# Modulation-vector (adaLN shift and scale) projection of the opening phase: column-tiled fp32 matmuls in place of mixed fp32 and split fp32r

A Trainium2 kernel in Tile, reviewed for correctness before it was run.

## The reference

~~~python
import math
import jax, jax.numpy as jnp
from jax import lax
import numpy as np
D_MODEL = 1024
BATCH = 1
SEQ = 1024
DEPTH = 1
GRID_W = 64
CTX_LEN = 256
NA_HEADS = 8
NA_HEAD_DIM = 64
NA_WIN_H = 8
NA_WIN_W = 16
RET_HEADS = 4
RET_QK_DIM = 128
RET_V_DIM = 256
RET_CHUNK = 128
D_FF = int(math.ceil(8 * D_MODEL / 3 / 128)) * 128
CONV_W = 3
ROPE_BASE = 10000.0
EPS = 1e-6
NA_W = NA_HEADS * NA_HEAD_DIM
RET_QK_W = RET_HEADS * RET_QK_DIM
RET_V_W = RET_HEADS * RET_V_DIM
IN_SPLITS = [NA_W, NA_W, NA_W, RET_QK_W, RET_QK_W, RET_V_W, RET_V_W, D_MODEL, D_MODEL]
IN_COLS = sum(IN_SPLITS)
IN_OFFSETS = [int(o) for o in np.cumsum(IN_SPLITS)[:-1]]
kernel_name = "hybrid_natten_retention_convffn_dit"
def _rmsnorm(x, g):
    xf = x.astype(jnp.float32)
    y = xf * lax.rsqrt(jnp.mean(xf * xf, axis=-1, keepdims=True) + EPS)
    return y.astype(x.dtype) * g
def _modulate(h, shift, scale):
    return h * (1.0 + scale) + shift
def _heads(t, n_heads):
    b, n, _ = t.shape
    return t.reshape(b, n, n_heads, -1).transpose(0, 2, 1, 3)
def _merge_heads(t):
    b, h, n, d = t.shape
    return t.transpose(0, 2, 1, 3).reshape(b, n, h * d)
def _rope_axis(t, pos):
    nf = t.shape[-1] // 2
    inv = ROPE_BASE ** (-jnp.arange(nf, dtype=jnp.float32) / nf)
    ang = pos.astype(jnp.float32)[:, None] * inv[None, :]
    cos = jnp.cos(ang).astype(t.dtype)
    sin = jnp.sin(ang).astype(t.dtype)
    t1, t2 = t[..., :nf], t[..., nf:]
    return jnp.concatenate([t1 * cos - t2 * sin, t1 * sin + t2 * cos], axis=-1)
def _rope2d(t, rows, cols):
    half = t.shape[-1] // 2
    return jnp.concatenate([_rope_axis(t[..., :half], rows), _rope_axis(t[..., half:], cols)], axis=-1)
def _na_latent(q, k, v, kc, vc, rpb):
    b, h, n_rows, w, hd = q.shape
    kh = min(NA_WIN_H, n_rows)
    kw = NA_WIN_W
    cols = np.arange(w)
    c_start = np.clip(cols - kw // 2, 0, w - kw)
    cidx = c_start[:, None] + np.arange(kw)[None, :]
    dc = cidx - cols[:, None] + (NA_WIN_W - 1)
    qs = q * (hd ** -0.5)
    def row_block(r):
        r_start = jnp.clip(r - kh // 2, 0, n_rows - kh)
        kb = lax.dynamic_slice_in_dim(k, r_start, kh, axis=2)
        vb = lax.dynamic_slice_in_dim(v, r_start, kh, axis=2)
        k_win = kb[:, :, :, cidx]
        v_win = vb[:, :, :, cidx]
        q_row = lax.dynamic_index_in_dim(qs, r, axis=2, keepdims=False)
        dr = r_start + jnp.arange(kh) - r + (NA_WIN_H - 1)
        bias = rpb[:, dr[None, :, None], dc[:, None, :]]
        s_loc = jnp.einsum('bhqd,bhiqjd->bhqij', q_row, k_win) + bias[None]
        s_loc = s_loc.reshape(b, h, w, kh * kw)
        s_ctx = jnp.einsum('bhqd,bhcd->bhqc', q_row, kc)
        p = jax.nn.softmax(jnp.concatenate([s_loc, s_ctx], axis=-1).astype(jnp.float32), axis=-1).astype(v.dtype)
        p_loc = p[..., :kh * kw].reshape(b, h, w, kh, kw)
        p_ctx = p[..., kh * kw:]
        return (jnp.einsum('bhqij,bhiqjd->bhqd', p_loc, v_win)
                + jnp.einsum('bhqc,bhcd->bhqd', p_ctx, vc))
    out = lax.map(row_block, jnp.arange(n_rows))
    return out.transpose(1, 2, 0, 3, 4)
def _na_context(qc, kc, vc):
    s = jnp.einsum('bhqd,bhkd->bhqk', qc * (qc.shape[-1] ** -0.5), kc)
    p = jax.nn.softmax(s.astype(jnp.float32), axis=-1).astype(vc.dtype)
    return jnp.einsum('bhqk,bhkd->bhqd', p, vc)
def _ret_scan(q, k, v, log_g, s0, strict):
    b, h, n, dk = q.shape
    dv = v.shape[-1]
    L = RET_CHUNK
    nc = n // L
    lg = log_g.astype(jnp.float32)
    pos = jnp.arange(L, dtype=jnp.float32)
    diff = pos[:, None] - pos[None, :]
    keep = (diff > 0) if strict else (diff >= 0)
    dmat = jnp.where(keep[None], jnp.exp(lg[:, None, None] * jnp.maximum(diff, 0.0)[None]), 0.0).astype(q.dtype)
    xi = jnp.exp(lg[:, None] * (pos + 1.0)[None]).astype(q.dtype)[None, :, :, None]
    zeta = jnp.exp(lg[:, None] * (L - 1.0 - pos)[None]).astype(q.dtype)[None, :, :, None]
    g_chunk = jnp.exp(lg * L).astype(q.dtype)[None, :, None, None]
    def to_chunks(t):
        return t.reshape(b, h, nc, L, t.shape[-1]).transpose(2, 0, 1, 3, 4)
    def step(state, qkv):
        qc, kc, vc = qkv
        scores = jnp.einsum('bhld,bhmd->bhlm', qc, kc) * dmat
        out = (jnp.einsum('bhlm,bhmv->bhlv', scores, vc)
               + jnp.einsum('bhld,bhdv->bhlv', qc, state) * xi)
        state = g_chunk * state + jnp.einsum('bhmd,bhmv->bhdv', kc * zeta, vc)
        return state, out
    s_fin, outs = lax.scan(step, s0, (to_chunks(q), to_chunks(k), to_chunks(v)))
    return outs.transpose(1, 2, 0, 3, 4).reshape(b, h, n, dv), s_fin
def _bi_retention(q, k, v, lg_f, lg_b, s_f, s_b):
    o_f, sf = _ret_scan(q, k, v, lg_f, s_f, False)
    o_b, sb = _ret_scan(jnp.flip(q, 2), jnp.flip(k, 2), jnp.flip(v, 2), lg_b, s_b, True)
    return o_f + jnp.flip(o_b, 2), sf, sb
def _ret_output(o, g):
    of = o.astype(jnp.float32)
    mu = jnp.mean(of, axis=-1, keepdims=True)
    var = jnp.mean(jnp.square(of - mu), axis=-1, keepdims=True)
    on = ((of - mu) * lax.rsqrt(var + EPS)).astype(o.dtype)
    return _merge_heads(on) * jax.nn.silu(g)
def _merge(o_na, o_ret, gate_na, gate_ret, w_proj_na, w_proj_ret, w_out):
    merged = jax.nn.sigmoid(gate_na) * (o_na @ w_proj_na) + jax.nn.sigmoid(gate_ret) * (o_ret @ w_proj_ret)
    return merged @ w_out
def _conv_ffn(h, w_up, conv_w, conv_b, w_down):
    u = h @ w_up
    n = u.shape[1]
    pad = CONV_W // 2
    up = jnp.pad(u, ((0, 0), (pad, pad), (0, 0)))
    u = sum(up[:, i:i + n] * conv_w[i] for i in range(CONV_W)) + conv_b
    a, val = jnp.split(u, 2, axis=-1)
    return (jax.nn.silu(a) * val) @ w_down
def setup_inputs(seed: int = 0) -> dict:
    key = jax.random.key(seed)
    ks = jax.random.split(key, 20)
    def nrm(k, shape, s):
        return jax.random.normal(k, shape, jnp.float32) * s
    base_decay = jnp.asarray(np.log(1.0 - 2.0 ** (-5.0 - np.arange(RET_HEADS))), jnp.float32)
    return {
        "x": nrm(ks[0], (BATCH, SEQ, D_MODEL), 1.0),
        "c": nrm(ks[1], (BATCH, D_MODEL), 1.0),
        "ctx": nrm(ks[2], (BATCH, CTX_LEN, D_MODEL), 1.0),
        "c_ctx": nrm(ks[3], (D_MODEL,), 1.0),
        "w_ada": nrm(ks[4], (DEPTH, D_MODEL, 6 * D_MODEL), 0.5 * D_MODEL ** -0.5),
        "b_ada": nrm(ks[5], (DEPTH, 6 * D_MODEL), 0.01),
        "norm1_g": 1.0 + nrm(ks[6], (DEPTH, D_MODEL), 0.01),
        "w_in": nrm(ks[7], (DEPTH, D_MODEL, IN_COLS), D_MODEL ** -0.5),
        "na_rpb": nrm(ks[8], (DEPTH, NA_HEADS, 2 * NA_WIN_H - 1, 2 * NA_WIN_W - 1), 0.1),
        "ret_log_decay_fwd": base_decay[None] * (1.0 + nrm(ks[9], (DEPTH, RET_HEADS), 0.05)),
        "ret_log_decay_bwd": base_decay[None] * (1.0 + nrm(ks[10], (DEPTH, RET_HEADS), 0.05)),
        "w_proj_na": nrm(ks[11], (DEPTH, NA_W, D_MODEL), NA_W ** -0.5),
        "w_proj_ret": nrm(ks[12], (DEPTH, RET_V_W, D_MODEL), RET_V_W ** -0.5),
        "w_out": nrm(ks[13], (DEPTH, D_MODEL, D_MODEL), D_MODEL ** -0.5),
        "norm2_g": 1.0 + nrm(ks[14], (DEPTH, D_MODEL), 0.01),
        "w_up": nrm(ks[15], (DEPTH, D_MODEL, 2 * D_FF), D_MODEL ** -0.5),
        "conv_w": nrm(ks[16], (DEPTH, CONV_W, 2 * D_FF), CONV_W ** -0.5),
        "conv_b": nrm(ks[17], (DEPTH, 2 * D_FF), 0.01),
        "w_down": nrm(ks[18], (DEPTH, D_FF, D_MODEL), D_FF ** -0.5),
        "final_norm_g": 1.0 + nrm(ks[19], (D_MODEL,), 0.01),
    }
def reference(x, c, ctx, c_ctx, w_ada, b_ada, norm1_g, w_in, na_rpb, ret_log_decay_fwd,
              ret_log_decay_bwd, w_proj_na, w_proj_ret, w_out, norm2_g, w_up, conv_w, conv_b,
              w_down, final_norm_g):
    b, n, _ = x.shape
    n_rows = n // GRID_W
    t = jnp.arange(n)
    rows = t // GRID_W
    cols = t % GRID_W
    c_silu = jax.nn.silu(c)[:, None, :]
    cctx_silu = jax.nn.silu(c_ctx)[None, :]
    for l in range(DEPTH):
        last = l == DEPTH - 1
        sh1, sc1, g1, sh2, sc2, g2 = jnp.split(c_silu @ w_ada[l] + b_ada[l], 6, axis=-1)
        csh1, csc1, cg1, csh2, csc2, cg2 = jnp.split(cctx_silu @ w_ada[l] + b_ada[l], 6, axis=-1)
        hx = _modulate(_rmsnorm(x, norm1_g[l]), sh1, sc1)
        hc = _modulate(_rmsnorm(ctx, norm1_g[l]), csh1, csc1)
        (xq, xk, xv, xrq, xrk, xrv, xrg, xga, xgb) = jnp.split(hx @ w_in[l], IN_OFFSETS, axis=-1)
        (cq, ck, cv, crq, crk, crv, crg, cga, cgb) = jnp.split(hc @ w_in[l], IN_OFFSETS, axis=-1)
        kc_na, vc_na = _heads(ck, NA_HEADS), _heads(cv, NA_HEADS)
        grid = lambda tt: _heads(tt, NA_HEADS).reshape(b, NA_HEADS, n_rows, GRID_W, NA_HEAD_DIM)
        o_na = _na_latent(grid(xq), grid(xk), grid(xv), kc_na, vc_na, na_rpb[l])
        o_na = _merge_heads(o_na.reshape(b, NA_HEADS, n, NA_HEAD_DIM))
        rk_scale = RET_QK_DIM ** -0.5
        qc_r, kc_r, vc_r = _heads(crq, RET_HEADS), _heads(crk, RET_HEADS) * rk_scale, _heads(crv, RET_HEADS)
        s_zero = jnp.zeros((b, RET_HEADS, RET_QK_DIM, RET_V_DIM), x.dtype)
        o_ret_c, s_f, s_b = _bi_retention(qc_r, kc_r, vc_r, ret_log_decay_fwd[l], ret_log_decay_bwd[l], s_zero, s_zero)
        q_r = _rope2d(_heads(xrq, RET_HEADS), rows, cols)
        k_r = _rope2d(_heads(xrk, RET_HEADS), rows, cols) * rk_scale
        o_ret_x, _, _ = _bi_retention(q_r, k_r, _heads(xrv, RET_HEADS), ret_log_decay_fwd[l], ret_log_decay_bwd[l], s_f, s_b)
        o_ret = _ret_output(o_ret_x, xrg)
        x = x + g1 * _merge(o_na, o_ret, xga, xgb, w_proj_na[l], w_proj_ret[l], w_out[l])
        hx2 = _modulate(_rmsnorm(x, norm2_g[l]), sh2, sc2)
        x = x + g2 * _conv_ffn(hx2, w_up[l], conv_w[l], conv_b[l], w_down[l])
        if not last:
            o_na_c = _merge_heads(_na_context(_heads(cq, NA_HEADS), kc_na, vc_na))
            o_ret_c = _ret_output(o_ret_c, crg)
            ctx = ctx + cg1 * _merge(o_na_c, o_ret_c, cga, cgb, w_proj_na[l], w_proj_ret[l], w_out[l])
            hc2 = _modulate(_rmsnorm(ctx, norm2_g[l]), csh2, csc2)
            ctx = ctx + cg2 * _conv_ffn(hc2, w_up[l], conv_w[l], conv_b[l], w_down[l])
    return _rmsnorm(x, final_norm_g)
_drawn_inputs = setup_inputs
def setup_inputs(seed=0):
    import zlib
    import numpy as np
    out = dict(_drawn_inputs(seed))
    spreads = {}
    factors = {'b_ada': 5.403,
     'norm1_g': 8.0,
     'na_rpb': 8.0,
     'norm2_g': 8.0,
     'conv_b': 8.0,
     'final_norm_g': 5.673}
    for name, (base, spread) in spreads.items():
        noise = np.random.default_rng([zlib.crc32(name.encode()), seed]).standard_normal(out[name].shape)
        drawn = base * np.exp(spread * noise) if base else spread * noise
        out[name] = __import__('jax').numpy.asarray(drawn.astype(out[name].dtype))
    for name, factor in factors.items():
        out[name] = (out[name] * factor).astype(out[name].dtype)
    return out
~~~

## The kernel before

This version passed the check below.

Parts that the change does not touch are left out, as marked.

~~~python
from contextlib import nullcontext
import concourse.bass as bass
import concourse.tile as tile
from concourse import mybir
from concourse._compat import with_exitstack
from concourse.masks import make_identity
F32 = mybir.dt.float32
F32R = mybir.dt.float32r
AF = mybir.ActivationFunctionType
ALU = mybir.AluOpType
AX = mybir.AxisListType
PSUM = bass.MemoryType.PSUM
DRAM = bass.MemoryType.DRAM
P = 128
D = 1024
KB = D // P
T = 1024
NTB = T // P
C = 256
NCB = C // P
GW = 64
GR = T // GW
NJ = 8
NA_HEADS = 8
HD = 64
NPAIR = NA_HEADS // 2
RH = 4
DV = 256
FF = 2816
NF = FF // P
NPE = KB // 2
EPS = 1e-6
RKS = 128.0 ** -0.5
NEG = -1.0e30
@with_exitstack
def tile_hybrid_layer(ctx, tc: tile.TileContext, io, dbg=None):
    nc = tc.nc
    vec, act, pool, pe, sync = nc.vector, nc.scalar, nc.gpsimd, nc.tensor, nc.sync
    def sb(name, side, bufs=1):
        return tc.alloc_tile_pool(name=name, bufs=bufs, side=side, reuse_waits="tile")
    def ps(name, side, bufs=1):
        return tc.alloc_tile_pool(name=name, bufs=bufs, side=side, space=PSUM, reuse_waits="tile")
    dram = tc.alloc_tile_pool(name="dram", bufs=1, space=DRAM)
    d_ona = dram.tile([GR, NJ, 8, NPAIR * P], F32, name="d_ona")
    d_oret = dram.tile([RH * 2, P, T], F32, name="d_oret")
    d_x1 = dram.tile([T, D], F32, name="d_x1")
    d_ada = dram.tile([32, P], F32, name="d_ada")
    d_s = dram.tile([6, 4, P, 512], F32, name="d_s")
    d_g = dram.tile([8, 4, P, 512], F32, name="d_g")
    d_gate = dram.tile([2 * KB, 2, P, 512], F32, name="d_gate")
    d_pn = dram.tile([KB, 2, P, 512], F32, name="d_pn")
    d_orr = dram.tile([RH * 2, P, T], F32, name="d_orr")
    d_a = dram.tile([7, NF // 2, P, 512], F32, name="d_a")
    d_h = dram.tile([NTB // 2, P, KB, P], F32, name="d_h")
    d_t = dram.tile([4, NTB // 2, P, KB // 2, P], F32, name="d_t")
    d_w = dram.tile([NF // 2, 4, P, 512], F32, name="d_w")
    cpool = sb("const", "left")
    edge = sb("edge", "right")
    tick = cpool.tile([P, 16], F32, name="pad")[:, 0:1]
    ex = cpool.tile([P, 5], F32, name="ex")
    edge.tile([P, 24], F32, name="pad")
    def const(name, shape):
        t = cpool.tile(shape, F32, name=name)
        sync.dma_start(t, io[name])
        return t
    ident = cpool.tile([P, P], F32, name="ident")
    make_identity(nc, ident)
    mhalf = cpool.tile([P, NTB + NCB], F32, name="mhalf")
    pool.memset(mhalf, -0.5)
    col = cpool.tile([P, 48], F32, name="col")
    wpool = sb("wstream", "left")
    def split(hi, lo, src, lo_eng=None):
        act.copy(hi, src)
        (lo_eng or vec).tensor_tensor(lo, src, hi.bitcast(F32), ALU.subtract)
    def rawload(src, pin=lambda ins: ins):
        raw = wpool.tile([P, 512], F32, tag="raw", bufs=3, name="raw")
        pin(sync.dma_start(raw, src))
        return raw
    def wtile():
        return wpool.tile([P, 2, 512], F32R, tag="wc", bufs=6, name="wc")
# ... lines 81 to 85 left out
    def chain(out, wcs, hi, lo, step=24):
        n = 4 * len(wcs)
        for k in range(n):
# ... lines 89 to 91 left out
            xh, xl = hi(k), lo(k)
            pe.matmul(out, wh, xh, start=k == 0, stop=False)
            pe.matmul(out, wh, xl, start=False, stop=False)
            pe.matmul(out, wl, xh, start=False, stop=k == n - 1)
            if (k + 1) % step == 0 and k + 1 < n:
                yield
# ... lines 98 to 100 left out
    def mm3(out, ah, al, bh, bl, first, last):
        pe.matmul(out, ah, bh, start=first, stop=False)
        pe.matmul(out, ah, bl, start=False, stop=False)
        pe.matmul(out, al, bh, start=False, stop=last)
    def perm(ap, c):
        return ap.rearrange("p (j r c) -> p r j c", j=NJ, c=c)
# ... lines 107 to 109 left out
    hc = [hcpool.tile([P, KB, C], F32R, name="hc0"), {}]
# ... lines 111 to 118 left out
    csp = sb("cs", "right")
    s0 = sb("start", "right")
    p0 = ps("start_ps", "right")
    ssq = cpool.tile([P, NTB + NCB], F32, name="ssq")
    rstd = cpool.tile([P, NTB + NCB], F32, name="rstd")
    xs, xT = {}, {}
    def s_tile(tag, bufs, n=D):
        return s0.tile([P, n], F32, tag=tag, bufs=bufs, name=tag)
# ... lines 127 to 137 left out
    def low(grid, half, kb, dt):
        p, n = (hxpool, 512) if grid else (hcpool, C)
        return p.tile([P, n], dt, tag=f"low{half}{kb}", name="low")
    for kb in (*range(KB // 2, KB), *range(KB // 2)):
        for half in range(2):
            hx[0][kb, half] = hxpool.tile([P, 512], F32R, tag=f"high{half}{kb}", name="hx0")
# ... lines 144 to 146 left out
    def p_tile(tag):
        return p0.tile([P, 512], F32, tag=tag, bufs=2 if tag == "tp" else 3, name=tag)
    for tag in ("tp", "c0", "c1"):
        p_tile(tag)
    tps = {}
    def transp(tb, kbs, tags=None):
        grid, half, i = tb < NTB, tb // 4 % 2 if tb < NTB else 0, tb % 4 if tb < NTB else tb - NTB
        for n, kb in enumerate(kbs):
            if i == 0:
                tps[grid, half, kb] = p_tile(tags[n]) if grid else tps[grid, half, kb - 1][:, C:] if kb % 2 else p_tile(tags[n])
            pe.transpose(tps[grid, half, kb][:, i * P : (i + 1) * P], xs[tb][:, kb * P : (kb + 1) * P], ident)
    copy = {"act": act.copy, "vec": vec.tensor_copy}
    moved = set()
    def evac_t(grid, half, kb, eng):
        moved.add((grid, half, kb))
        x = xT[grid, kb, half]
        copy[eng](x, tps[grid, half, kb][:, : x.shape[-1]])
    def turned(grid, half, kb):
        x = xT[grid, kb, half]
# ... lines 166 to 171 left out
    def mod_v(grid, half, kb, v=None):
        modv[grid, half, kb] = s_tile("vh", 3, 512) if v is None else v
        vec.tensor_scalar(modv[grid, half, kb], turned(grid, half, kb), *(cx if grid else ca)[kb], ALU.mult, ALU.add)
    def mod_l(grid, half, kb):
        lo = low(grid, half, kb, F32R)
        h = hxp(0, kb, half * 512, 512) if grid else hcp(0, kb, 0, C)
        vec.tensor_tensor(lo, modv[grid, half, kb], h.bitcast(F32), ALU.subtract)
        (hx if grid else hc)[1][kb, half] = lo
    ccol = s0.tile([P, KB, 2], F32, name="ccol")
    cs2 = csp.tile([P, D], F32, name="cs")
    def load_cc():
        sync.dma_start(ccol, io["ccol"])
    def silu_cc():
        act.activation(ccol, ccol, AF.Silu)
    def load_bc():
        sync.dma_start(cs2, io["cvec"][0:1].to_broadcast([P, D]))
    def silu_bc():
        act.activation(cs2, cs2, AF.Silu)
    ag, agh, agl, arow, arow_s, acolT = {}, {}, {}, {}, {}, {}
    ccr = s0.tile([P, KB, 4], F32R, name="ccr")
    sel = s0.tile([4, 2], F32, name="sel")
    NEX = 2
    def load_ag(g, q):
        ag[g, q] = s_tile("x", 14)
        sync.dma_start(ag[g, q], io["w_ada1g"][g, q])
    def ag_hi(g, q):
        agh[g, q] = s0.tile([P, D], F32R, tag="ahl", bufs=6, name="agh")
        act.copy(agh[g, q], ag[g, q])
    def ag_lo(g, q):
        agl[g, q] = s0.tile([P, D], F32R, tag="ahl", bufs=6, name="agl")
        vec.tensor_tensor(agl[g, q], ag[g, q], agh[g, q].bitcast(F32), ALU.subtract)
    def split_cc():
        act.copy(ccr[:, :, 0:2], ccol)
        vec.tensor_tensor(ccr[:, :, 2:4], ccol, ccr[:, :, 0:2].bitcast(F32), ALU.subtract)
        vec.tensor_tensor(sel, ident[:4, 0:2], ident[:4, 2:4], ALU.add)
    def ag_mm(g, q):
        if q == 0:
            arow[g] = p_tile("tp")
        for e in range(2):
            k, es = 2 * q + e, slice(e * 512, e * 512 + 512)
            if g < NEX:
                pe.matmul(arow[g][:2], ccol[:, k], ag[g, q][:, es], start=k == 0, stop=k == KB - 1)
            else:
                pe.matmul(arow[g][:4], ccr[:, k], agh[g, q][:, es], start=k == 0, stop=False)
                pe.matmul(arow[g][:4], ccr[:, k], agl[g, q][:, es], start=False, stop=k == KB - 1)
    def ag_ev(g, eng):
        n = 2 if g < NEX else 4
        arow_s[g] = s0.tile([4, 512], F32, tag="arow", bufs=1, name="arow")[:n]
        copy[eng](arow_s[g], arow[g][:n])
    def ag_tr(g):
        acolT[g] = p_tile("tp")
        for n in range(4):
            o, a = acolT[g][:, 2 * n : 2 * n + 2], arow_s[g][:, n * P : n * P + P]
            if g < NEX:
                pe.transpose(o, a, ident[:2, :2])
            else:
                pe.matmul(o, a, sel, start=True, stop=True)
    def ag_fin(g):
        kbs = slice(2 * g, 2 * g + 2)
        t = acol[:, :, kbs].rearrange("p s k i -> p i k s")
        bb = cst["b"][:, 0:16].rearrange("p (i k) -> p i k", i=2)
        vec.tensor_tensor(t, acolT[g][:, 0:8].rearrange("p (i k s) -> p i k s", i=2, k=2), bb[:, :, kbs].unsqueeze(3).to_broadcast([P, 2, 2, 2]), ALU.add)
        vec.tensor_tensor(t[:, 1], t[:, 1], cst["g"][:, 0, kbs].unsqueeze(2).to_broadcast([P, 2, 2]), ALU.mult)
        for kb in (2 * g, 2 * g + 1):
            for s, c in enumerate((cx, ca)):
                c[kb] = (acol[:, s, kb, 1:2], acol[:, s, kb, 0:1])
    acol = cpool.tile([P, 2, KB, 2], F32, name="acol")
    first = [[wtile() for _ in range(2)] for _ in range(3)]
    cx, ca = {}, {}
    fraw = {}
# ... lines 242 to 244 left out
    def split_hi(half, t):
        act.copy(first[t][half][:, 0], fraw[half, t])
    def split_lo(half, t):
        vec.tensor_tensor(first[t][half][:, 1], fraw[half, t], first[t][half][:, 0].bitcast(F32), ALU.subtract)
# ... lines 249 to 261 left out
    def mm_tile():
        return pmm.tile([P, 512], F32, tag="mm", bufs=2, name="mm")
# ... lines 264 to 270 left out
    def gate_fill(p, tag, bufs, g, wg):
        db, br = g
        for half in range(2):
            m = mm_tile()
            yield from chain(m, wg, hxs(0, half), hxs(1, half), STEP)
            t = p.tile([P, 512], F32, tag=tag, bufs=bufs, name="gs")
            act.copy(t, m)
            act.dma_start(d_gate[db * 2 + br, half], t)
            if half:
                spilled[g] = True
            yield
    STEP = 3
    NA_FILL = 5
    RET_FILL = 3
    NK = T + C
# ... lines 286 to 292 left out
    def place_lows():
        for i in range(2):
            kls.append([na.tile([P, NK], F32R, name=f"kL{i}{h}") for h in range(2)])
            for h in range(2):
                b = slice(64 - h * 64, 128 - h * 64)
                pool.memset(kls[i][h][b].bitcast(F32), 0.0)
    class Pair:
        def __init__(self, pr):
            self.pr = pr
            self.qS = [na.tile([P, T], F32R, tag=f"qS{h}", bufs=2, name=f"qS{h}") for h in range(2)]
            self.kH = [na.tile([P, NK], F32R, tag=f"kH{h}", bufs=2, name=f"kH{h}") for h in range(2)]
            self.kL = kls[pr % 2]
            self.vT = na.tile([P, NK], F32, tag="vT", bufs=1, name="vT")
        def evac_hi(self, t, half, h, m):
            a, b = slice(h * 64, h * 64 + 64), slice(64 - h * 64, 128 - h * 64)
            if t == 0:
                act.activation(local(self.qS[h][a], half), flat8(m[a]), AF.Copy, scale=HD ** -0.5)
            elif t == 2:
                act.copy(self.vT[:, T:NK] if half == 2 else local(self.vT, half), m[:, :C] if half == 2 else flat8(m))
            elif half < 2:
                act.copy(local(self.kH[h][a], half), flat8(m[a]))
            else:
                k = self.kH[h]
                act.copy(k[a, T:NK], m[a, :C])
                sync.dma_start(k[b].bitcast(F32), k[a].bitcast(F32))
        def evac_lo(self, t, half, h, m):
            a, b = slice(h * 64, h * 64 + 64), slice(64 - h * 64, 128 - h * 64)
            q, k, kl = self.qS[h], self.kH[h].bitcast(F32), self.kL[h]
            if t == 0:
# ... lines 322 to 339 left out
        def values(self):
            self.V = na.tile([P, NJ + NCB, 2, 2, HD], F32R, tag="V", bufs=1, name="V")
            for g0, n in ((0, 4), (4, 4), (8, 2)):
                tp = pna.tile([P, 4, 2, HD], F32, tag="pt", bufs=2, name="vtp")
                for i in range(n):
                    pe.transpose(tp[:, i].rearrange("p a b -> p (a b)"), self.vT[:, (g0 + i) * P : (g0 + i + 1) * P], ident)
                hi = self.V[:, g0 : g0 + n, :, 0, :]
                act.copy(hi, tp[:, :n])
                vec.tensor_tensor(self.V[:, g0 : g0 + n, :, 1, :], tp[:, :n], hi.bitcast(F32), ALU.subtract)
        def load_bias(self):
            self.bias = []
            for h in range(2):
                t = na.tile([P, 896], F32, tag="bias", bufs=2, name="bias")
                sync.dma_start(t, io["na_bias"][self.pr * 2 + h])
                self.bias.append(t)
    class Unit:
# ... lines 356 to 362 left out
        def scores(self):
            j, nl, nt, k0, pair = self.j, self.nl, self.nt, self.g0 * P, self.pair
            boff = 0 if j == 0 else (640 if j == NJ - 1 else 256)
            sl = [pna.tile([P, 512], F32, tag="sl", bufs=2, name="sl") for _ in range(2)]
            sc = pna.tile([P, 2, 512], F32, tag="sc", bufs=1, name="sc")[:, :, :C]
            self.st = st = na.tile([P, 16], F32, tag="st", bufs=3, name="st")
            self.Pm = Pm = [na.tile([P, 640], F32, tag="P", bufs=2, name="P") for _ in range(2)]
            for h in range(2):
                q = pair.qS[h][:, j * P : (j + 1) * P]
                k, kl = pair.kH[h], pair.kL[h]
                pe.matmul(sl[h][:, :nl], q, k[:, k0 : k0 + nl], start=True, stop=False)
                pe.matmul(sl[h][:, :nl], q, kl[:, k0 : k0 + nl], start=False, stop=True)
                pe.matmul(sc[:, h], q, k[:, T:NK], start=True, stop=False)
                pe.matmul(sc[:, h], q, kl[:, T:NK], start=False, stop=True)
            for h in range(2):
                vec.tensor_tensor_reduce(out=Pm[h][:, :nl], in0=sl[h][:, :nl], in1=pair.bias[h][:, boff : boff + nl], op0=ALU.add, op1=ALU.max, scale=1.0, scalar=NEG, accum_out=st[:, h : h + 1])
# ... lines 379 to 386 left out
        def transp(self, part):
            if part == 0:
                self.PT = [na.tile([P, 5, 2, P], F32R, tag="PT", bufs=2, name="PT") for _ in range(2)]
                for h in range(2):
                    tp = pna.tile([P, 4, P], F32, tag="pt", bufs=2, name="ptp")
                    for c in range(4):
                        pe.transpose(tp[:, c], self.Pm[h][:, c * P : (c + 1) * P], ident)
                    PT = self.PT[h]
                    act.copy(PT[:, 0:4, 0], tp)
                    vec.tensor_tensor(PT[:, 0:4, 1], tp, PT[:, 0:4, 0].bitcast(F32), ALU.subtract)
            elif self.nch == 5:
                tp = pna.tile([P, 4, P], F32, tag="pt", bufs=2, name="ptp")
                for h in range(2):
                    pe.transpose(tp[:, h], self.Pm[h][:, 4 * P : 5 * P], ident)
                for h in range(2):
                    PT = self.PT[h]
                    act.copy(PT[:, 4, 0], tp[:, h])
                    vec.tensor_tensor(PT[:, 4, 1], tp[:, h], PT[:, 4, 0].bitcast(F32), ALU.subtract)
        def values(self):
            R = pna.tile([P, 2, 2 * P], F32, tag="pt", bufs=2, name="R")
            for h in range(2):
                for c in range(self.nch):
                    g = self.g0 + c if c < self.ng else NJ + c - self.ng
                    pe.matmul(R[:, h], self.pair.V[:, g, h].rearrange("p a b -> p (a b)"), self.PT[h][:, c].rearrange("p a b -> p (a b)"), start=c == 0, stop=c == self.nch - 1)
            self.rs = rs = na.tile([P, 2, P], F32, tag="rs", bufs=1, name="rs")
            act.copy(rs, R[:, :, P : 2 * P])
            vec.tensor_tensor(rs, R[:, :, 0:P], rs, ALU.add)
        def output(self):
            tq = pna.tile([P, 4, 2, HD], F32, tag="pt", bufs=2, name="tq")
            for h in range(2):
                pe.transpose(tq[:, h].rearrange("p a b -> p (a b)"), self.rs[:, h], ident)
            oq = na.tile([P, 2, HD], F32, tag="oq", bufs=2, name="oq")
            for h in range(2):
# ... lines 420 to 424 left out
    def ada_load():
        w = na.tile([P, D], F32, tag="aw", bufs=2, name="aw")
# ... lines 427 to 435 left out
    KH = KB // 2
    NH, PLAIN, PRE = NF // 2, 2, 6
# ... lines 438 to 468 left out
    dec = cpool.tile([P, RH, 6], F32, name="dec")
# ... lines 470 to 492 left out
    def next_hi(i):
        nxt[i] = place if i else wtile()
        act.copy(nxt[i][:, 0], nraw[i])
    def next_lo(i):
        vec.tensor_tensor(nxt[i][:, 1], nraw[i], nxt[i][:, 0].bitcast(F32), ALU.subtract)
# ... lines 498 to 506 left out
    def ctx_mm(t):
        m = mt[0, t, 2] = pna.tile([P, 512], F32, tag="pt", bufs=2, name="cm")
        mm_a(m[:, :C], first[t], hcs(0), hcs(1))
    ch = {}
    with tc.manual_schedule():
        load_ag(0, 0)
        load_cc()
        load_x(0)
        load_x(1)
        silu_cc()
        split_cc()
        square_x(0)
        rstd_x(0, 1)
        scale_x(0)
        ag_mm(0, 0)
        load_ag(0, 1)
        ag_mm(0, 1)
        transp(0, (2,), ("c0",))
        transp(0, (3,), ("c1",))
# ... lines 526 to 678 left out
        evac_t(True, 1, 3, "act")
        transp(7, (6,), ("tp",))
        evac_t(True, 1, 6, "act")
        load_ag(3, 0)
        load_ag(3, 1)
        split_hi(1, 1)
        first_mm(1, 0)
        mod_l(True, 1, 2)
        ag_hi(2, 0)
        mod_v(True, 1, 3)
        mod_h(True, 1, 3)
        ag_lo(2, 0)
        ag_hi(2, 1)
        mod_l(True, 1, 3)
        ag_lo(2, 1)
        first_mm(1, 1)
        ag_hi(2, 2)
        ag_lo(2, 2)
        load_ag(3, 2)
        load_ag(3, 3)
        load_bc()
        load_ex()
        next_load(0)
        ag_hi(2, 3)
        ag_lo(2, 3)
        ag_mm(2, 0)
        ag_mm(2, 1)
        first_mm(1, 2)
        transp(4, (5,), ("tp",))
        transp(5, (5,), ("tp",))
        transp(6, (5,), ("tp",))
        transp(7, (5,), ("tp",))
        ag_mm(2, 2)
        ag_mm(2, 3)
        ag_hi(3, 0)
        ag_lo(3, 0)
        silu_bc()
        evac_t(True, 1, 5, "act")
        ag_hi(3, 1)
        split_lo(1, 1)
        scale_x(9)
        scale_x(8)
        ag_lo(3, 1)
        ag_ev(2, "act")
        split_hi(1, 0)
        split_lo(1, 0)
        ag_hi(3, 2)
        first_mm(1, 3)
        ag_tr(2)
        ag_fin(2)
        ag_mm(3, 0)
        ag_mm(3, 1)
        mod_h(True, 0, 4)
        mod_v(True, 0, 4)
        mod_l(True, 0, 4)
        mod_h(True, 1, 4)
        mod_v(True, 1, 4)
        mod_l(True, 1, 4)
        ag_lo(3, 2)
        ag_hi(3, 3)
        ag_lo(3, 3)
        first_mm(0, 4)
        transp(8, (2,), ("tp",))
        transp(9, (2,), ("tp",))
        transp(8, (3,), ("tp",))
        transp(9, (3,), ("tp",))
        mod_h(True, 0, 5)
        mod_v(True, 0, 5)
        mod_l(True, 0, 5)
# ... lines 748 to 812 left out
        next_load(1)
        s0.release()
        na = sb("na", "right")
        for shape, dt, tag, bufs in (
# ... lines 817 to 824 left out
        ):
            na.tile(shape, dt, tag=tag, bufs=bufs, name=tag)
        place = na.tile([P, NJ + NCB, 2, 2, HD], F32R, tag="V", bufs=1, name="place").rearrange("p g h i d -> p (g h i d)")
# ... lines 828 to 939 left out
    cosT = rc.tile([P, NTB + 1, 2, 32], F32, name="rope")
    sync.dma_start(cosT, io["rope"])
    Dm = rc.tile([P, RH, P], F32, name="Dm")
    def decay_masks():
        dtab = rt.tile([P, 4, P], F32, tag="dtab", bufs=1, name="dtab")
        sync.dma_start(dtab, io["dtab"])
        for h in range(RH):
            f, b = lg[:, 0, h : h + 1], lg[:, 1, h : h + 1]
            e1 = rt.tile([P, P], F32, tag="A0", bufs=1, name="e1")
# ... lines 949 to 953 left out
    class Head:
        def __init__(self, h):
# ... lines 956 to 960 left out
            self.oi = 1 - self.ci
            self.kbs = (*range(KH, KB), *range(KH)) if h else range(KB)
            self.wr = {}
            for kb in (4, 5, 0, 1, 6, 7, 2, 3) if h > 1 else self.kbs:
                t = rt.tile([P, 2, 512], F32R, tag="wx", bufs=6, name="wx") if kb >= (KH if h else 6) else None
                self.wr[kb] = wload(io["w_ret"][h, kb], into=t)
            self.init = [rt.tile([P, DV], F32, tag=f"init{i}", bufs=2, name=f"init{i}") for i in range(2)]
# ... lines 968 to 973 left out
        def front(self, i):
            src, tb = (hcp, i) if i < NCB else (hxp, self.order[i - NCB])
            c0 = P if i < NCB else 0
            m = mm_tile()
            for n, kb in enumerate(self.kbs):
                xh, xl = src(0, kb, tb * P, P), src(1, kb, tb * P, P)
                w = self.wr[kb]
# ... lines 981 to 984 left out
            self.v[i] = v = rt.tile([P, 2, DV], F32R, tag=f"v{vtag}", bufs=1, name="v")
            act.copy(v[:, 0], m[:, 256:512])
            vec.tensor_tensor(v[:, 1], m[:, 256:512], v[:, 0].bitcast(F32), ALU.subtract)
            r0 = rt.tile([P, 2, 2, 2, 32], F32, tag="r0", bufs=2, name="r0")
            self.r0[i] = r0f = r0.rearrange("p q a t i -> p q (a t i)")
            if i < NCB:
                act.copy(r0f[:, 1], m[:, P : 2 * P])
                return
            r1 = rt.tile([P, 2, 2, 2, 32], F32, tag="r1", bufs=2, name="r1")
            mv = m[:, 0:256].rearrange("p (q a t i) -> p q a t i", q=2, a=2, t=2)
            for a, ti in ((0, tb), (1, NTB)):
                cs = cosT[:, ti, 0].unsqueeze(1).unsqueeze(1).to_broadcast([P, 2, 2, 32])
                sn = cosT[:, ti, 1].unsqueeze(1).to_broadcast([P, 2, 32])
                vec.tensor_tensor(r0[:, :, a], mv[:, :, a], cs, ALU.mult)
                vec.scalar_tensor_tensor(r1[:, :, a, 0], mv[:, :, a, 1], -1.0, sn, ALU.mult, ALU.mult)
                vec.tensor_tensor(r1[:, :, a, 1], mv[:, :, a, 0], sn, ALU.mult)
            pool.tensor_tensor(r0f, r0f, r1.rearrange("p q a t i -> p q (a t i)"), ALU.add)
        def turn(self, i):
# ... lines 1003 to 1005 left out
            tp = prt.tile([P, 2, P], F32, tag="s", bufs=2, name="tp")
            for q in range(2):
                pe.transpose(tp[:, q], self.r0[i][:, q], ident)
            self.qk[tb] = qkt = rt.tile([P, 2, 2, P], F32R, tag=f"qk{tb}", bufs=1, name="qk")
            act.copy(qkt[:, 0], tp)
            vec.tensor_tensor(qkt[:, 1], tp, qkt[:, 0].bitcast(F32), ALU.subtract)
        def state(self, i):
            k, v = self.r0[i][:, 1], self.v[i]
            kz = rt.tile([P, 2, 2, P], F32R, tag="kz", bufs=2, name="kz")
            dS = prt.tile([P, 2, DV], F32, tag="w", bufs=2, name="dS")
# ... lines 1016 to 1032 left out
            if n + 1 < NTB:
                nx = self.order[n + 1]
                s = rt.tile([P, DV], F32, tag=f"st{nx}", bufs=1, name="st")
                vec.scalar_tensor_tensor(s, self.sts[tb], self.dec(4 + self.ci), dS[:, self.ci], ALU.mult, ALU.add)
                self.sts[nx] = s
            if n > 0:
                d = rt.tile([P, DV], F32, tag=f"ds{tb}", bufs=1, name="ds")
                act.copy(d, dS[:, self.oi])
                self.dss[tb] = d
        def mix_a(self, n):
# ... lines 1043 to 1045 left out
            SS = rt.tile([P, 2, 2, DV], F32R, tag="SS", bufs=1, name="SS")
            for i, s in ((self.ci, self.sts[tb]), (self.oi, run)):
                act.copy(SS[:, 0, i], s)
                pool.tensor_tensor(SS[:, 1, i], s, SS[:, 0, i].bitcast(F32), ALU.subtract)
            if n + 1 < NTB:
                self.run = rt.tile([P, DV], F32, tag="run", bufs=2, name="run")
                vec.scalar_tensor_tensor(self.run, run, self.dec(4 + self.oi), self.dss[tb], ALU.mult, ALU.add)
            Ap = prt.tile([P, P], F32, tag="s", bufs=2, name="Ap")
            mm3(Ap, k[:, 0], k[:, 1], q[:, 0], q[:, 1], True, True)
            A0 = rt.tile([P, P], F32, tag="A0", bufs=1, name="A0")
            self.A[n] = A = rt.tile([P, 2, P], F32R, tag="Ahl", bufs=2, name="A")
            vec.tensor_tensor(A0, Ap, Dm[:, self.h], ALU.mult)
            split(A[:, 0], A[:, 1], A0)
            Q = prt.tile([P, 2, DV], F32, tag="w", bufs=2, name="Q")
            SSf = SS.rearrange("p l i v -> p l (i v)")
            mm3(Q.rearrange("p i v -> p (i v)"), q[:, 0], q[:, 1], SSf[:, 0], SSf[:, 1], True, True)
            self.o[n] = o = rt.tile([P, DV], F32, tag="o", bufs=3, name="o")
            act.activation(o, Q[:, 0], AF.Copy, scale=self.dec(2))
            vec.scalar_tensor_tensor(o, Q[:, 1], self.dec(3), o, ALU.mult, ALU.add)
        def mix_b(self, n):
            A, v, o = self.A[n], self.v[self.order.index(self.back[n]) + NCB], self.o[n]
            O = prt.tile([P, DV], F32, tag="O", bufs=2, name="O")
            mm3(O, A[:, 0], A[:, 1], v[:, 0], v[:, 1], True, True)
            vec.tensor_tensor(o, O, o, ALU.add)
            bs = rt.tile([P, 6], F32, tag="bs", bufs=2, name="bs")
            mvr = rt.tile([P, 4], F32, tag="mvr", bufs=2, name="mvr")
# ... lines 1072 to 1076 left out
        def mix_c(self, n):
            tb, o = self.back[n], self.o[n]
            tp = prt.tile([P, 2, P], F32, tag="s", bufs=2, name="tpo")
            for b in range(2):
                pe.transpose(tp[:, b], o[:, b * P : (b + 1) * P], ident)
            h = self.h
            ot = rt.tile([P, 2, P], F32, tag="ot", bufs=2, name="ot")
            act.copy(ot, tp)
            act.dma_start(d_oret[2 * h : 2 * h + 2, :, tb * P : (tb + 1) * P].rearrange("b p t -> p b t"), ot)
    class Mix:
# ... lines 1087 to 1134 left out
    STEP = 2
# ... lines 1136 to 1157 left out
    KH = KB // 2
    def g_ps(name):
        return pg.tile([P, 512], F32, tag="g", bufs=6, name=name)
    def g_raw(name):
        return rr.tile([P, 512], F32, tag="r", bufs=10, name=name)
    hxT = {c: [tg.tile([P, KH, 512], F32R, name=f"hx{c}{i}") for i in range(2)] for c in ("T2", "T1", "T3", "T4")}
    ona = [onap.tile([P, NPAIR, T], F32R, name=f"ona{i}") for i in range(2)]
# ... lines 1165 to 1183 left out
    for n, raw in enumerate(onr):
        tp = pg.tile([P, NPAIR, P], F32, tag="g", bufs=6, name="tpn")
        for k in range(NPAIR):
            pe.transpose(tp[:, k], raw[:, k * P : (k + 1) * P], ident)
        dst = [ona[w][:, :, n * P : (n + 1) * P] for w in range(2)]
        act.copy(dst[0], tp)
        vec.tensor_tensor(dst[1], tp, dst[0].bitcast(F32), ALU.subtract)
    def open3(out, ah, al, bh, bl, first, last):
        for n, (a, b) in enumerate(((ah, bh), (ah, bl), (al, bh))):
            pe.matmul(out, a, b, start=first and n == 0, stop=last and n == 2, skip_group_check=True)
    class Seven:
        loaded = False
# ... lines 1196 to 1213 left out
        def step(self, n):
            if n == 0:
# ... lines 1216 to 1219 left out
                self.prod(self.X, self.a11, "B11", True, False)
                act.copy(self.p1, self.X)
            elif n == 1:
                self.prod(self.Y, self.s2, "T2", True, False)
# ... lines 1224 to 1243 left out
    HALVES = {"B11": (0, 0), "B21": (KH, 0), "B22": (KH, 1)}
    def interleaved(n0, n):
        return [(i, k) for _, i, k in sorted((7 * i + 2 * k, i, k) for i in range(n0, n) for k in range(7))]
    class Gates(Seven):
# ... lines 1248 to 1261 left out
        def tmp(self):
            return gr.tile([P, 512], F32, tag="p", bufs=6, name="pu")
# ... lines 1264 to 1270 left out
        def dst(self, b, half):
            self.c[b, half] = gr.tile([P, 512], F32, tag="c", bufs=5, name="c")
# ... lines 1273 to 1275 left out
        def fetch(self, b, half):
            if self.kind == "ret" or b == 0:
                self.o = gr.tile([P, 512], F32, tag="o", bufs=2, name="o")
                sync.dma_start(self.o, d_oret[2 * self.n + b, :, half * 512 : half * 512 + 512] if self.kind == "ret" else d_pn[self.n, half])
        def done(self, b, half, t=None, src=None):
            t = self.c[b, half]
            src, n, cs = t if src is None else src, self.n, slice(half * 512, half * 512 + 512)
            act.activation(t, src, AF.Silu if self.kind == "ret" else AF.Sigmoid)
            if self.kind == "ret" or b == 0:
                vec.tensor_tensor(t, t, self.o, ALU.mult)
# ... lines 1286 to 1291 left out
    for db in range(KB):
# ... lines 1293 to 1296 left out
        for half in range(2):
            sl_ = slice(half * 512, half * 512 + 512)
            m = g_ps("pn")
            mm_a(m, wp, lambda k: ona[0][:, k, sl_], lambda k: ona[1][:, k, sl_])
            t = onap.tile([P, 512], F32, tag="pn", bufs=3, name="pnt")
            if (db, 0) in spilled:
                g = onap.tile([P, 512], F32, tag="sg", bufs=2, name="sgt")
# ... lines 1304 to 1306 left out
            else:
                act.copy(t, m)
            sync.dma_start(d_pn[db, half], t)
        if db % 2 == 0:
# ... lines 1311 to 1313 left out
    a2 = cpool.tile([P, KB], F32, name="a2")
    pool.tensor_scalar(a2, col[:, 32:40], 1.0, None, ALU.add)
    pool.tensor_tensor(a2, a2, gcol[:, 1], ALU.mult)
    tpa = g_ps("tpa")
    pe.transpose(tpa[:32, :P], col[:, 16:48], ident)
    arow = ap_.tile([32, P], F32, name="arow")
    act.copy(arow, tpa[:32, :P])
    sync.dma_start(d_ada, arow)
    ap_.release()
    onap.release()
# ... lines 1324 to 1328 left out
    def orr_split(half, k, raw):
        i, kb = (k // KH if half else 1 - k // KH), k % KH + KH * half
        orr[half, k] = [hxpool.tile([P, 512], F32R, tag=f"{t}{i}{kb}", bufs=1, name="orr") for t in ("high", "low")]
# ... lines 1332 to 1334 left out
    for n, (i, k) in enumerate(steps):
# ... lines 1336 to 1340 left out
        if n0 - KH - 1 <= n < n0 - 1:
            fetched.append(orr_load(wpool.tile([P, 512], F32, tag="raw", bufs=3, name="raw"), 0, n - n0 + KH + 1))
# ... lines 1343 to 1353 left out
    def gtile(half, dt, name):
        return gpool[half].tile([P, 512], dt, tag="g", bufs=2 * KB + 1, name=name)
# ... lines 1356 to 1365 left out
    gate1 = wop.tile([P, D], F32, name="gate1")
    def brow(i, t):
        sync.dma_start(t, d_ada[8 * i : 8 * i + 8].rearrange("a b -> (a b)").unsqueeze(0).to_broadcast([P, D]))
        return t
    mg = {}
# ... lines 1371 to 1399 left out
    for kb in range(KB):
        t = wop.tile([P, 2, 512], F32R, tag="wo", bufs=KB, name="wo")
# ... lines 1402 to 1406 left out
    h2 = [[h2p.tile([P, 2, 512], F32R, tag="h2", bufs=KB, name="h2a") for _ in range(KB)], None]
# ... lines 1408 to 1410 left out
    for kb in (6, 7, 0, 1, 2, 3, 4, 5):
        t = (wop if kb >= 6 else op).tile([P, 2, 512], F32R, tag="wx", bufs=2, name="wx") if kb >= 4 else None
        wo[kb, 1] = wload(io["w_out"][1, kb], into=t)
    def out_proj(tb):
        half, ts = tb // 4, slice((tb % 4) * P, (tb % 4 + 1) * P)
        x1 = op.tile([P, D], F32, tag="x1", bufs=3, name="x1")
        xr = op.tile([P, D], F32, tag="xn", bufs=2, name="xn")
        sync.dma_start(x1, io["x"][tb * P : (tb + 1) * P])
        for dh in range(2):
            cs = slice(dh * 512, dh * 512 + 512)
            m = po.tile([P, 512], F32, tag="o", bufs=2, name="om")
            for kb in range(KB):
# ... lines 1423 to 1428 left out
        ss = op.tile([P, 2], F32, tag="ss", bufs=2, name="ss")
# ... lines 1430 to 1434 left out
    def norm_out(tb, xr):
        half, ts = tb // 4, slice((tb % 4) * P, (tb % 4 + 1) * P)
        if tb == 4:
            h2[1] = [(gtile(0, F32R, "h2h"), gtile(0, F32R, "h2l")) for _ in range(KB)]
        vr = op.tile([P, KB, P], F32, tag="v", bufs=2, name="v")
        if half:
            vo = op.tile([P, KB, P], F32, tag="vo", bufs=1, name="vo")
            sync.dma_start(vo, d_h[tb - 4])
        for kg in range(2):
            tp = po.tile([P, 4, P], F32, tag="t", bufs=2, name="tp2")
            for k in range(4):
                pe.transpose(tp[:, k], xr[:, (kg * 4 + k) * P : (kg * 4 + k + 1) * P], ident)
            for k in range(4):
                kb = kg * 4 + k
# ... lines 1449 to 1479 left out
    def u_tile(n):
        return pu[n // 2 % 2].tile([P, T], F32, tag="u", bufs=2, name="u")
# ... lines 1482 to 1496 left out
    cw = tap.tile([P, 2 * NF, 3], F32, name="cw")
    sync.dma_start(cw, io["conv_w"])
    cb = tap.tile([P, 2 * NF], F32, name="cb")
    sync.dma_start(cb, io["conv_b"])
    A11, A12, A22, S1, S2, S3, S4 = range(7)
    def ur_load(src):
        t = rp.tile([P, 512], F32, tag="r", bufs=12, name="ur")
# ... lines 1504 to 1516 left out
    def conv(j, gate, value):
        at = tap.tile([P, T], F32, tag="act", bufs=3, name="at")
        ta = tap.tile([P, T], F32, tag="ta", bufs=1, name="ta")
        for br, u, dst in ((0, gate, ta), (1, value, at)):
# ... lines 1521 to 1523 left out
            vec.scalar_tensor_tensor(dst[:, 0 : T - 1], u[:, 1:T], cw[:, blk, 2:3], dst[:, 0 : T - 1], ALU.mult, ALU.add)
        act.activation(ta, ta, AF.Silu)
        lo, hi = at[:, 0:512], at[:, 512:1024]
        if j < NH:
# ... lines 1528 to 1541 left out
    def comb(c):
        t = [tpl.tile([P, 4, KH, P], F32R, name=f"T{c}{i}") for i in range(2)]
# ... lines 1544 to 1548 left out
    class Up(Seven):
# ... lines 1550 to 1558 left out
        def raw(self, src):
            return ur_load(src) if src is not None else rp.tile([P, 512], F32, tag="r", bufs=12, name="s")
        def tmp(self):
            return gtile(0, F32, "pu")
        def banks(self):
# ... lines 1564 to 1566 left out
            self.u = [tap.tile([P, T], F32, tag="uu", bufs=4, name="uu") for _ in range(2)]
# ... lines 1568 to 1575 left out
        def c11(self):
            act.copy(self.dst(0, 0), self.X)
        def done(self, b, half):
            if (b, half) == (0, 1):
                conv(self.j, *self.u)
    DOWN = (("A11", "B11"), ("S2", "T2"), ("A12", "B21"), ("S3", "T3"), ("S1", "T1"), ("A22", "T4"), ("S4", "B22"))
# ... lines 1582 to 1614 left out
    fg = dp.tile([P, D], F32, name="fg")
    sync.dma_start(fg, io["final_g"].to_broadcast([P, D]))
    gate2 = brow(3, dp.tile([P, D], F32, name="gate2"))
    ssf = dp.tile([P, NTB, 5], F32, name="ssf")
    QB = NTB // 2
    NL = 4
    def dw_tile(tag, bufs):
        return dp.tile([P, 512], F32, tag=tag, bufs=bufs, name=tag)
    def operands(p, j):
        a, w = h2p.tile([P, 2, 512], F32R, tag="h2", bufs=KB, name="ahl"), wtile()
# ... lines 1625 to 1636 left out
    def gs(dh):
        return slice(dh * 512, dh * 512 + 512)
    banks = [[pd[g].tile([P, 512], F32, tag="y", bufs=4, name="y") for _ in range(QB)] for g in range(2)]
    def steps(p, js, first, last):
        g = p % 2
        for j in js:
            a, w = operands(p, j)
            for b in range(QB):
                ts = slice(b * P, (b + 1) * P)
                open3(banks[g][b], a[:, 0, ts], a[:, 1, ts], w[:, 0], w[:, 1], first and j == 0, last and j == NH - 1)
    part = {}
# ... lines 1648 to 1653 left out
    def finish(tb, dh):
        s, ts = ssf[:, tb], slice(tb * P, (tb + 1) * P)
        pool.tensor_scalar(s[:, 3:4], s[:, dh : dh + 1], 1.0 / D, s[:, 2:3], ALU.mult, ALU.add)
        pool.tensor_tensor(s[:, 4:5], s[:, 3:4], mhalf[:, 0:1], ALU.pow)
# ... lines 1658 to 1665 left out
    for b in range(QB):
        act.copy(p1[b], banks[0][b])
    steps(1, range(NH), True, True)
    for b in range(QB):
# ... lines 1670 to 1705 left out
    with tc.manual_schedule():
        tl = [operands(6, j) for j in range(NH - NL, NH)]
        for b in range(QB):
            ts = slice(b * P, (b + 1) * P)
            for i, (a, w) in enumerate(tl):
                open3(banks[0][b], a[:, 0, ts], a[:, 1, ts], w[:, 0], w[:, 1], False, i == NL - 1)
# ... lines 1712 to 1732 left out
def layout(inputs):
# ... lines 1734 to 1743 left out
    out["w_ada1g"] = ac(w1.transpose(4, 0, 2, 1, 3, 5).reshape(NPE, 4, P, 1024))
    out["ccol"] = ac(out["cvec"].reshape(2, KB, P).transpose(2, 1, 0))
    out["w_ada2"] = ac(w_ada[:, 2048:].T.reshape(32, P, D))
    out["norm2"] = ac(g["norm2_g"])
# ... lines 1748 to 1804 left out
def build(nc, arrays):
    io = {k: nc.dram_tensor(f"in_{k}", a.shape, mybir.dt.from_np(a.dtype), kind="ExternalInput").ap() for k, a in arrays.items()}
    io["out"] = nc.dram_tensor("out_0_dram", (T, D), F32, kind="ExternalOutput").ap()
# ... lines 1808 to 1818 left out
~~~

## The change

The shift and scale vectors of the first norm are projected from the silu of `c` and `c_ctx` with a stationary operand of two columns, or of four for half of the groups, which leaves most of the PE array idle and, for that half, needs hi/lo splits on ScalarE and VectorE. The new code pads the stationary operand to 32 columns with zeros. It runs four fp32 matmuls per weight tile, each at its own 32-column strip of the array, so that the four outputs fill the four quadrants of one PSUM bank. A selection matmul with `sel` then adds the two contraction halves and turns the rows into columns. The split tiles and their instructions go away.

~~~diff
--- before.py
+++ after.py
@@ -176,62 +176,46 @@
         lo = low(grid, half, kb, F32R)
         h = hxp(0, kb, half * 512, 512) if grid else hcp(0, kb, 0, C)
         vec.tensor_tensor(lo, modv[grid, half, kb], h.bitcast(F32), ALU.subtract)
         (hx if grid else hc)[1][kb, half] = lo
-    ccol = s0.tile([P, KB, 2], F32, name="ccol")
+    ccin = s0.tile([P, KB, 2], F32, name="ccin")
+    ccol = s0.tile([P, KB, 32], F32, name="ccol")
+    vec.memset(ccol, 0.0)
     cs2 = csp.tile([P, D], F32, name="cs")
     def load_cc():
-        sync.dma_start(ccol, io["ccol"])
+        sync.dma_start(ccin, io["ccol"])
     def silu_cc():
-        act.activation(ccol, ccol, AF.Silu)
+        act.activation(ccol[:, :, 0:2], ccin, AF.Silu)
     def load_bc():
         sync.dma_start(cs2, io["cvec"][0:1].to_broadcast([P, D]))
     def silu_bc():
         act.activation(cs2, cs2, AF.Silu)
-    ag, agh, agl, arow, arow_s, acolT = {}, {}, {}, {}, {}, {}
-    ccr = s0.tile([P, KB, 4], F32R, name="ccr")
-    sel = s0.tile([4, 2], F32, name="sel")
-    NEX = 2
+    ag, arow, arow_s, acolT = {}, {}, {}, {}
+    sel = s0.tile([P, 4], F32, name="sel")
     def load_ag(g, q):
         ag[g, q] = s_tile("x", 14)
         sync.dma_start(ag[g, q], io["w_ada1g"][g, q])
-    def ag_hi(g, q):
-        agh[g, q] = s0.tile([P, D], F32R, tag="ahl", bufs=6, name="agh")
-        act.copy(agh[g, q], ag[g, q])
-    def ag_lo(g, q):
-        agl[g, q] = s0.tile([P, D], F32R, tag="ahl", bufs=6, name="agl")
-        vec.tensor_tensor(agl[g, q], ag[g, q], agh[g, q].bitcast(F32), ALU.subtract)
-    def split_cc():
-        act.copy(ccr[:, :, 0:2], ccol)
-        vec.tensor_tensor(ccr[:, :, 2:4], ccol, ccr[:, :, 0:2].bitcast(F32), ALU.subtract)
-        vec.tensor_tensor(sel, ident[:4, 0:2], ident[:4, 2:4], ALU.add)
+    def make_sel():
+        a, b = (ident[:, c : c + 64].rearrange("p (i c) -> p i c", i=2)[:, :, 0:2] for c in (0, 64))
+        vec.tensor_tensor(sel.rearrange("p (i s) -> p i s", i=2), a, b, ALU.add)
     def ag_mm(g, q):
         if q == 0:
             arow[g] = p_tile("tp")
-        for e in range(2):
-            k, es = 2 * q + e, slice(e * 512, e * 512 + 512)
-            if g < NEX:
-                pe.matmul(arow[g][:2], ccol[:, k], ag[g, q][:, es], start=k == 0, stop=k == KB - 1)
-            else:
-                pe.matmul(arow[g][:4], ccr[:, k], agh[g, q][:, es], start=k == 0, stop=False)
-                pe.matmul(arow[g][:4], ccr[:, k], agl[g, q][:, es], start=False, stop=k == KB - 1)
+        for n in range(4):
+            k, r = 2 * q + n // 2, slice(32 * n, 32 * n + 32)
+            pe.matmul(arow[g][r, 0:256], ccol[:, k], ag[g, q][:, n * 256 : n * 256 + 256], start=q == 0, stop=q == 3, tile_position=(0, 32 * n))
     def ag_ev(g, eng):
-        n = 2 if g < NEX else 4
-        arow_s[g] = s0.tile([4, 512], F32, tag="arow", bufs=1, name="arow")[:n]
-        copy[eng](arow_s[g], arow[g][:n])
+        arow_s[g] = s0.tile([P, 256], F32, tag="arow", bufs=1, name="arow")
+        copy[eng](arow_s[g], arow[g][:, 0:256])
     def ag_tr(g):
         acolT[g] = p_tile("tp")
-        for n in range(4):
-            o, a = acolT[g][:, 2 * n : 2 * n + 2], arow_s[g][:, n * P : n * P + P]
-            if g < NEX:
-                pe.transpose(o, a, ident[:2, :2])
-            else:
-                pe.matmul(o, a, sel, start=True, stop=True)
+        for k in range(2):
+            pe.matmul(acolT[g][:, 4 * k : 4 * k + 4], arow_s[g][:, k * P : k * P + P], sel, start=True, stop=True)
     def ag_fin(g):
         kbs = slice(2 * g, 2 * g + 2)
         t = acol[:, :, kbs].rearrange("p s k i -> p i k s")
         bb = cst["b"][:, 0:16].rearrange("p (i k) -> p i k", i=2)
-        vec.tensor_tensor(t, acolT[g][:, 0:8].rearrange("p (i k s) -> p i k s", i=2, k=2), bb[:, :, kbs].unsqueeze(3).to_broadcast([P, 2, 2, 2]), ALU.add)
+        vec.tensor_tensor(t, acolT[g][:, 0:8].rearrange("p (k i s) -> p i k s", i=2, k=2), bb[:, :, kbs].unsqueeze(3).to_broadcast([P, 2, 2, 2]), ALU.add)
         vec.tensor_tensor(t[:, 1], t[:, 1], cst["g"][:, 0, kbs].unsqueeze(2).to_broadcast([P, 2, 2]), ALU.mult)
         for kb in (2 * g, 2 * g + 1):
             for s, c in enumerate((cx, ca)):
                 c[kb] = (acol[:, s, kb, 1:2], acol[:, s, kb, 0:1])
@@ -513,9 +497,9 @@
         load_cc()
         load_x(0)
         load_x(1)
         silu_cc()
-        split_cc()
+        make_sel()
         square_x(0)
         rstd_x(0, 1)
         scale_x(0)
         ag_mm(0, 0)
@@ -683,25 +667,17 @@
         load_ag(3, 1)
         split_hi(1, 1)
         first_mm(1, 0)
         mod_l(True, 1, 2)
-        ag_hi(2, 0)
         mod_v(True, 1, 3)
         mod_h(True, 1, 3)
-        ag_lo(2, 0)
-        ag_hi(2, 1)
         mod_l(True, 1, 3)
-        ag_lo(2, 1)
         first_mm(1, 1)
-        ag_hi(2, 2)
-        ag_lo(2, 2)
         load_ag(3, 2)
         load_ag(3, 3)
         load_bc()
         load_ex()
         next_load(0)
-        ag_hi(2, 3)
-        ag_lo(2, 3)
         ag_mm(2, 0)
         ag_mm(2, 1)
         first_mm(1, 2)
         transp(4, (5,), ("tp",))
@@ -709,21 +685,16 @@
         transp(6, (5,), ("tp",))
         transp(7, (5,), ("tp",))
         ag_mm(2, 2)
         ag_mm(2, 3)
-        ag_hi(3, 0)
-        ag_lo(3, 0)
         silu_bc()
         evac_t(True, 1, 5, "act")
-        ag_hi(3, 1)
         split_lo(1, 1)
         scale_x(9)
         scale_x(8)
-        ag_lo(3, 1)
         ag_ev(2, "act")
         split_hi(1, 0)
         split_lo(1, 0)
-        ag_hi(3, 2)
         first_mm(1, 3)
         ag_tr(2)
         ag_fin(2)
         ag_mm(3, 0)
@@ -733,11 +704,8 @@
         mod_l(True, 0, 4)
         mod_h(True, 1, 4)
         mod_v(True, 1, 4)
         mod_l(True, 1, 4)
-        ag_lo(3, 2)
-        ag_hi(3, 3)
-        ag_lo(3, 3)
         first_mm(0, 4)
         transp(8, (2,), ("tp",))
         transp(9, (2,), ("tp",))
         transp(8, (3,), ("tp",))
~~~

## The check

The check is the build for the chip, then a run in the instruction-level simulator with its race detector on. The run must end, and the outputs must be finite and agree with the reference within bounds. The ways it can end:

A. it passes
B. a data race: two accesses to the same memory (SBUF, PSUM or DRAM) that nothing orders, a PSUM bank conflict among them
C. a semaphore race: a wait that different increments can meet, or an increment or clear that is not ordered with a wait and can change what the wait sees
D. deadlock or hang: instructions wait on each other for ever, whether the build finds the cycle, the simulator stops, or the run times out
E. NaN or inf turns up in an output or on the way
F. wrong values: finite, but they differ from the reference by more than the check allows
G. a read of memory that was never written or still holds another tile's data, or an access out of bounds
H. the build refuses the kernel: no space, an operand or instruction that the hardware rules do not allow, or a check of the builder such as low-precision accumulation
I. the chip stops the program with an error

## The review, before the run

**Layout and indices.** The host array is unchanged: `w1.transpose(4, 0, 2, 1, 3, 5).reshape(NPE, 4, P, 1024)`. The old code read it as e·512 + i·256 + k·128 + p, because it unpacked `"p (i k s)"` from 128-column blocks.
- The new slice `n * 256 : n * 256 + 256` gives n = 2e + i, and `k = 2 * q + n // 2` is the right contraction block.
- Row 32n + s of `arow` holds vector s, part i, half e.
- `sel[p, i, s]` is `ident[p, 32i+s] + ident[p, 64+32i+s]`, so it adds rows 32i+s and 64+32i+s, which are e = 0 and e = 1.
- `ag_tr` writes column 4k + 2i + s, and `ag_fin` now reads `"p (k i s) -> p i k s"`. These agree.

**PSUM accumulation.** In quadrant n the group runs q = 0..3, with `start=q == 0, stop=q == 3`. Four groups are open in one bank at once. By the Trainium skill's "PSUM — Partial Sum Buffer" page, a starting matmul clears only the bank × quadrants it writes, so the four starts do not disturb each other. A bank-only group check would object here, and `open3` shows that some group check exists, since it passes `skip_group_check=True`. That is a doubt.

In `ag_tr` two complete groups share a bank one after the other. The second start clears bits, not data, so columns 0:4 survive.

**Uninitialised reads.** `ag_ev` copies all 128 partitions of `arow[g][:, 0:256]`. Each output is exactly 32 rows (`ccol[:, k]` has 32 columns), so every row is written. Padding columns come from `vec.memset(ccol, 0.0)`, and Silu then overwrites 0:2. Tile orders memset, Silu and matmul by their overlap on `ccol`. Unused rows hold 0 and meet zeros in `sel`, so no NaN enters.

**Operand rules.** The output starts at 0/32/64/96 and `tile_position=(0, 32 * n)` matches it; K is 128 from partition 0. The operands are fp32. The skill's PSUM page says float32r matmuls force the full column group, so avoiding fp32r here is right. N = 256 fits a bank. The remaining question is whether the builder takes fp32 at column tile 96.

**Slots of tag "x" (14).** Removing `ag_hi`/`ag_lo` keeps `ag[2, *]` alive until `ag_mm(2, *)`, which now comes after `load_ag(3, 3)`.
- Live at that load are x blocks 4–7 (`transp(4..7, (5,))` is still ahead), blocks 8 and 9 (scaled and transposed later), four `ag[2]` and four `ag[3]`. That makes 6 + 4 + 4 = 14, exactly full.
- Blocks 0–3 must already be free. The old version at `load_ag(3, 1)` held 6 + 4 + 2 = 12, which left room for at most two more. A remaining half-0 transpose would keep its block alive, and none appears in the shown stretch after it.
- So 14 fits with nothing to spare. Even a wait there would be sync waiting on PE, and PE's `ag_mm(2, 0)` does not need that load.

**PSUM slots.** `arow` and `acolT` take "tp" tiles at the same places as before, and `arow_s` keeps one buffer with the same order of use.

**SBUF space.** Six 4 KiB "ahl" slots and `ccr` go. `ccin`, a 1 KiB `ccol` and a slightly larger `sel` come. `s0` shrinks, and `na` still follows `s0.release()`.

**Leftover names.** All eight `ag_hi` and eight `ag_lo` calls are removed, and `split_cc` is replaced by `make_sel`. No shown line uses `ccr`, `agh` or `NEX`.

**Races.** All writes to `arow` are on PE in order. The evacuation is a tracked read of the same tile. `ident` is written before `make_sel` reads it.

**Numerics.** Full fp32 replaces a two-term split for groups 2 and 3, and the sum over e is an fp32 add. Accuracy does not fall.

**Least trust:** the x-tag count at `load_ag(3, 3)`, and the check's view of four open fp32 groups in one bank with explicit tile positions.

A 77, B 2, C 1, D 6, E 1, F 4, G 2, H 6, I 1.
Forecast: A.

## The result

The version passed the check. It also gave the right result on a Trainium2 chip.

## Which parts matter

Each of these was run through the same check:

- the change without its part at lines 180 to 193 (from `ccol = s0.tile([P, KB, 2], F32, name="ccol")`) of the kernel before: was refused by the build ("AssertionError: tensor_tensor partition size mismatch: AP[0] has 4 partitions, AP[1] has 128 partitions /   line 1783, in kernel: build(nc, arrays) /   line 1777, in build: tile_hybrid_layer(tc, io)")

## Why

**Four groups in one bank.** `ag_mm` opens four accumulation groups in one "tp" tile, one per strip `r = slice(32 * n, 32 * n + 32)`, and keeps them open from q = 0 to q = 3. Each has its own `start=q == 0, stop=q == 3`. All four starts fall in q = 0, and each names a different 32-partition quadrant, so none clears another's written-bits. Each output spans its quadrant's 32 partitions exactly, and the column of `tile_position=(0, 32 * n)` equals its start partition. The version passed the check without the `skip_group_check=True` that `open3` passes. Two groups open in one quadrant would share its written-bits, and a start of one could make the other lose its partial sums (not run).

**Evacuation of all partitions.** `copy[eng](arow_s[g], arow[g][:, 0:256])` reads all 128 partitions, although only rows 32n and 32n + 1 carry results. This is safe because `ccol` has 32 columns, so every row is written. `vec.memset(ccol, 0.0)` makes rows 32n + 2 to 32n + 31 zero. Without the memset the matmuls would read padding that was never written, and the zeros in `sel` would not excuse that (not run). `silu_cc` writes only `ccol[:, :, 0:2]`, from the separate `ccin`, so the load cannot overwrite the padding. Memset, activation and matmul overlap on `ccol`, which orders them.

**Index order.** In `ag_mm`, n = 2e + i, where e is the contraction half and i selects shift or scale. `make_sel` adds `ident` columns 32i + s and 64 + 32i + s, which are the rows for e = 0 and e = 1. `ag_tr` writes column 4k + 2i + s, and `ag_fin` reads `"p (k i s) -> p i k s"`. Keeping the old `"p (i k s)"` would have the same shape and would build, but it would swap the entries with i ≠ k (not run).

**Two groups in `acolT`.** The group for k = 0 is complete before the start for k = 1. That start clears bits and not data, and the columns are disjoint.

**Shape of `sel`.** The one run with a part left out keeps the old `sel = s0.tile([4, 2], F32, name="sel")` under the new `make_sel`. It was refused with "AP[0] has 4 partitions, AP[1] has 128 partitions". So `sel` must span the 128 partitions of the `ident` slices. The run stopped there and says nothing of the two-column `ccol` it also kept.

**Slots of tag "x".** The group-2 weight tiles are now read by `ag_mm(2, *)`, later in code than `load_ag(3, 2)` and `load_ag(3, 3)`. Before, `ag_lo(2, *)` was their last reader. The pass shows that no deadlock over the 14 slots follows.

**Not settled.** The true peak of "x" depends on lines left out, so "exactly full" is unconfirmed. No run shows what would happen with fewer slots. Nor does a run isolate the padding, the tile positions or the unpacking order. The code explains why they are right, and the pass agrees.

## On a chip

The version also gave the right result on a Trainium2 chip, so little is left open for these inputs. In general, the page "PSUM — Partial Sum Buffer" of the Trainium skill says that a start which clears another group's bits gives wrong numbers on the chip without an error. A simulator pass on such a layout is therefore worth confirming by a comparison on the chip, as was done here.

## The review in hindsight

The forecast was right. The deciding step was to follow one index through four places: "Row 32n + s of `arow` holds vector s, part i, half e", then `sel`, then the columns of `ag_tr`, then the new unpacking in `ag_fin`. The second was to ask what fills the rows that carry no result: "every row is written", and the padding is zero. These two close the likeliest routes to wrong values and to NaN.

The doubt over four open groups in a bank was raised from `open3` and left as a doubt. That was fair, since the group check itself is not shown, and the version then passed the check.

One step is weaker than it reads. "So 14 fits with nothing to spare" rests on which x blocks are still live, and that depends on left-out lines. The fallback, "Even a wait there would be sync waiting on PE", also needs a condition: `load_ag(3, 2)` stands before `ag_mm(2, 0)` in code. If it needed a group-2 slot, the earlier instruction would wait for the later one's read. That resolves only if nothing between them ties PE to the waiting load. It also needs the builder to let PE's later read go ahead of the waiting load, which the printed lines do not show, and the review walked through neither.

## What to carry to other kernels

When small matmuls are packed into column strips of one PSUM bank, check that each open group has its own 32-partition quadrant and that the column of the tile position equals the output's start partition. If all partitions are then read, check that every row is written, and that the padding is zero and not merely multiplied by zero later. When a packing changes the order of blocks, carry one index from the load to the final unpacking, because a wrong order of equal-sized axes keeps the shape and can build without complaint. Helper tensors such as a selection matrix must change their partition count together with the operands that fill them, as the refused run shows.
